# A change to a kernel

A Trainium2 kernel in Tile. Each change is traced through the code before it is run; then its result is given, and at the end why.

## The inputs

From the reference program:

~~~python
D_MODEL = 1024
BATCH = 1
SEQ = 2048
DEPTH = 1
HEAD_DIM = 64
CONV_WIDTH = D_MODEL // 2
CONV_GROUPS = CONV_WIDTH // HEAD_DIM
CONV_K = 3
LRU_WIDTH = D_MODEL
LRU_HEADS = LRU_WIDTH // HEAD_DIM
LRU_CONV_K = 4
LRU_C = 8.0
MIX_WIDTH = CONV_WIDTH + LRU_WIDTH
IN_COLS = 3 * CONV_WIDTH + 2 * LRU_WIDTH
D_FF = 4 * D_MODEL
EPS = 1e-6
kernel_name = "hymba_style_shortconv_rglru_block"
_drawn_inputs = setup_inputs
def setup_inputs(seed: int = 0) -> dict:
    key = jax.random.key(seed)
    ks = jax.random.split(key, 20)
    L = DEPTH
    nrm = jax.random.normal
    x = nrm(ks[0], (BATCH, SEQ, D_MODEL), jnp.float32)
    norm_mix_g = 1.0 + 0.02 * nrm(ks[1], (L, D_MODEL), jnp.float32)
    w_in = nrm(ks[2], (L, D_MODEL, IN_COLS), jnp.float32) * D_MODEL ** -0.5
    conv_w = nrm(ks[3], (L, CONV_K, CONV_WIDTH), jnp.float32) * CONV_K ** -0.5
    rnn_conv_w = nrm(ks[4], (L, LRU_CONV_K, LRU_WIDTH), jnp.float32) * LRU_CONV_K ** -0.5
    rnn_conv_b = 0.01 * nrm(ks[5], (L, LRU_WIDTH), jnp.float32)
    w_a = nrm(ks[6], (L, LRU_HEADS, HEAD_DIM, HEAD_DIM), jnp.float32) * HEAD_DIM ** -0.5
    b_a = 0.01 * nrm(ks[7], (L, LRU_WIDTH), jnp.float32)
    w_x = nrm(ks[8], (L, LRU_HEADS, HEAD_DIM, HEAD_DIM), jnp.float32) * HEAD_DIM ** -0.5
    b_x = 0.01 * nrm(ks[9], (L, LRU_WIDTH), jnp.float32)
    a_c = jax.random.uniform(ks[10], (L, LRU_WIDTH), jnp.float32, 0.9, 0.999)
    s = a_c ** (1.0 / LRU_C)
    lru_lambda = jnp.log(s) - jnp.log1p(-s)
    g_norm_conv = 1.0 + 0.02 * nrm(ks[11], (L, CONV_WIDTH), jnp.float32)
    g_norm_rnn = 1.0 + 0.02 * nrm(ks[12], (L, LRU_WIDTH), jnp.float32)
    w_out = nrm(ks[13], (L, MIX_WIDTH, D_MODEL), jnp.float32) * MIX_WIDTH ** -0.5
    norm_mlp_g = 1.0 + 0.02 * nrm(ks[14], (L, D_MODEL), jnp.float32)
    w_mlp_in = nrm(ks[15], (L, D_MODEL, D_FF), jnp.float32) * D_MODEL ** -0.5
    w_mlp_out = nrm(ks[16], (L, D_FF, D_MODEL), jnp.float32) * D_FF ** -0.5
    final_norm_g = 1.0 + 0.02 * nrm(ks[17], (D_MODEL,), jnp.float32)
    return {"x": x, "norm_mix_g": norm_mix_g, "w_in": w_in, "conv_w": conv_w,
            "rnn_conv_w": rnn_conv_w, "rnn_conv_b": rnn_conv_b,
            "w_a": w_a, "b_a": b_a, "w_x": w_x, "b_x": b_x,
            "lru_lambda": lru_lambda, "g_norm_conv": g_norm_conv,
            "g_norm_rnn": g_norm_rnn, "w_out": w_out, "norm_mlp_g": norm_mlp_g,
            "w_mlp_in": w_mlp_in, "w_mlp_out": w_mlp_out,
            "final_norm_g": final_norm_g}
def setup_inputs(seed=0):
    import zlib
    import numpy as np
    out = dict(_drawn_inputs(seed))
    spreads = {}
    factors = {'b_a': 28.086,
     'b_x': 21.869,
     'g_norm_conv': 82.129,
     'g_norm_rnn': 62.939,
     'norm_mlp_g': 13.776,
     'final_norm_g': 23.358}
    for name, (base, spread) in spreads.items():
        noise = np.random.default_rng([zlib.crc32(name.encode()), seed]).standard_normal(out[name].shape)
        drawn = base * np.exp(spread * noise) if base else spread * noise
        out[name] = __import__('jax').numpy.asarray(drawn.astype(out[name].dtype))
    for name, factor in factors.items():
        out[name] = (out[name] * factor).astype(out[name].dtype)
    return out
~~~

## The kernel

This version passes the check below. Parts that the changes do not touch are left out, as marked.

~~~python
from contextlib import ExitStack
import concourse.bass as bass
import concourse.tile as tile
from concourse import mybir
from concourse._compat import with_exitstack
from concourse.masks import make_identity
F32 = mybir.dt.float32
F32R = mybir.dt.float32r
AF = mybir.ActivationFunctionType
ALU = mybir.AluOpType
MUL, ADD, SUB, MAX = ALU.mult, ALU.add, ALU.subtract, ALU.max
P = 128
# ... lines 13 to 15 left out
TB = 512
NB = SEQ // TB
NT = TB // P
NLRU = 8
# ... lines 20 to 22 left out
NS = DFF // 512
# ... lines 24 to 33 left out
SOONER = 200
PERIOD = 4
# ... lines 36 to 38 left out
ORDER = (1, 2, 6, 5, 7, 3, 4)
def KEEP(u, n):
    return 3 <= u < n + 3
ROWS = [
    ("norm_mix_g", 8),
    ("conv_w", 12),
    ("rnn_conv_w", 32),
    ("rnn_conv_b", 8),
    ("b_a", 8),
    ("b_x", 8),
    ("b_x_swapped", 8),
# ... lines 50 to 68 left out
):
    nc = tc.nc
    V = nc.vector
# ... lines 72 to 77 left out
    cp = ctx.enter_context(tc.tile_pool(name="cp", bufs=1))
# ... lines 79 to 81 left out
    xp = ctx.enter_context(tc.tile_pool(name="xp", bufs=3))
    sp = ctx.enter_context(tc.tile_pool(name="sp", bufs=4))
    dp = ctx.enter_context(
        tc.tile_pool(name="dp", bufs=2, space=bass.MemoryType.DRAM)
    )
    psp = ctx.enter_context(
        tc.tile_pool(name="psp", bufs=4, space=bass.MemoryType.PSUM)
    )
    elsewhere = set()
    def temp(name, shape=(P, 2, TB), dt=F32):
        if name in elsewhere:
            return wp.tile(list(shape), dt, tag="w", name=name)
        return tp.tile(list(shape), dt, tag="t", name=name)
    def wtile(name, shape, dt=F32):
        return wp.tile(list(shape), dt, tag="w", name=name)
# ... lines 97 to 103 stand in the diff
        v = w[:, col : col + 256].rearrange("(k p) c -> p k c", p=P)
        return [v[:, 0:4, :], v[:, 4:8, :]], (P, 4, 256)
    def src_row(w, row):
        v = w[row : row + 256, :].rearrange("(j p) n -> p j n", p=P)
        return [v[:, 0:1, :], v[:, 1:2, :]], (P, 1, D)
    def src_quad(w, row):
        v = w[row : row + 512, :].rearrange("(h j p) n -> p h j n", p=P, j=2)
        return [
            v[:, i, :, 512 * c : 512 * c + 512] for i in range(2) for c in range(2)
        ], (P, 2, 512)
    units = []
    PAIRED = 2
    UNITS = ("x0", "g0", "x1", "c0", "g1", "x2", "v0", "g2", "x3", "b0", "g3", "c1", "v1", "b1")
    COLS = dict(x=COL_X, g=COL_G, c=COL_C, v=COL_V, b=COL_B)
    for b in range(NB):
        for nm in UNITS if b < PAIRED else ():
            units.append((nm, src_col(w_in, COLS[nm[0]] + 256 * int(nm[1]))))
        for pr in range(4):
            units.append(("oB%d" % pr, src_row(w_out, 512 + 256 * pr)))
        for pr in range(2):
            units.append(("oA%d" % pr, src_row(w_out, 256 * pr)))
# ... lines 125 to 128 left out
    def put_by(u, tiles):
        cache[units[u][0]] = []
        for part in tiles:
            row = []
            for t in part:
                d = dp.tile(list(t.shape), F32, name="d_w")
                nc.sync.dma_start(d, t.bitcast(F32))
                row.append(d)
            cache[units[u][0]].append(row)
# ... lines 138 to 140 left out
    def load_tiles(srcs, shape, name, new):
        tiles = []
        for s in srcs:
            r = new(name, shape)
            nc.sync.dma_start(r, s)
            tiles.append(r)
        return tiles
    def split_into(hi, lo, src, lo_engine=None):
        nc.scalar.copy(hi, src)
        return (lo_engine or V).tensor_tensor(lo, src, hi.bitcast(F32), SUB).ins
    def load_unit(u):
# ... lines 152 to 158 left out
        for hi_d, lo_d in zip(*cache[units[u][0]]):
            for to, d, nm in ((his, hi_d, "w_hi"), (los, lo_d, "w_lo")):
                t = wtile(nm, shape, F32R)
                made_at["sp"] = nc.sync.dma_start(t.bitcast(F32), d).ins
                to.append(t)
        splits[u] = (his, los)
    def split_unit(u, lo_engine=None):
# ... lines 166 to 172 left out
        for r in raws.pop(u):
# ... lines 174 to 176 left out
            his.append(hi)
            los.append(lo)
        splits[u] = (his, los)
    def take(nm, ahead=AHEAD, lo_engine=None):
# ... lines 181 to 191 left out
        return splits.pop(u)
    def passes(s, m):
        return [(s[0], m[0]), (s[0], m[1]), (s[1], m[0])]
    def mm_cols(ps, w, h, j, lo=0, hi=TB, ks=range(KD)):
        for k in ks:
            pl = passes(w, h)
            for i, (ws, hs) in enumerate(pl):
                nc.tensor.matmul(
                    ps[:, j, lo:hi],
                    ws[k // 4][:, k % 4, j * P : (j + 1) * P],
# ... lines 202 to 206 left out
    def col_unit(nm, h, ahead=AHEAD):
        if nm in made:
            return made.pop(nm)
        w = take(nm, ahead)
        if BG_UNITS <= cursor[0] < BG_UNITS + 9:
            for _ in range(BG_STEPS):
                step()
        ps = psum("ps_" + nm[0])
# ... lines 215 to 218 left out
    def mm_rows(ps, y, w, j, t, first, final):
        pl = passes(y, w)
        for i, (ys, ws) in enumerate(pl):
            for half in range(2):
                nc.tensor.matmul(
                    ps[:, half, :],
                    ys[:, j, t * P : (t + 1) * P],
                    ws[j][:, 0, half * 512 : (half + 1) * 512],
                    start=first and i == 0,
# ... lines 228 to 234 left out
    nc.scalar.copy(ones_r, ones_raw)
# ... lines 236 to 238 left out
    def load_x(b, ths=(0, 1)):
        for th in ths:
            for dh in range(2):
                r = temp("x")
                r0 = b * TB + th * 256
# ... lines 244 to 250 left out
    def load_xt(b, qs=range(4)):
        for q in qs:
            r = temp("xT")
            nc.sync.dma_start(
                r,
                x_t[q * 256 : q * 256 + 256, b * TB : b * TB + TB].rearrange(
# ... lines 257 to 262 left out
    def gain(src):
        g = temp("gain", (P, D))
        nc.sync.dma_start(g, src[None, :].broadcast_to([P, D]))
# ... lines 266 to 270 left out
    gates = []
    def split_gates(r):
# ... lines 273 to 275 left out
        gates[:] = hi, lo, 0
    gates_kept = []
    def keep_gates():
        for t in gates[:2]:
            d = dp.tile([P, NLRU, P], F32, name="d_gate")
            nc.sync.dma_start(d, t.bitcast(F32))
            gates_kept.append(d)
    def half_gates(k):
        n = NLRU // 2
        t = temp("gate_half", (P, 2, n, P), F32R)
        for i, d in enumerate(gates_kept):
            nc.sync.dma_start(t[:, i].bitcast(F32), d[:, n * k : n * k + n, :])
        gates[:] = t[:, 0], t[:, 1], n * k
    def start_w(u, i):
        srcs, shape = units[u][1]
        raws.setdefault(u, []).extend(load_tiles(srcs[i : i + 1], shape, "raw", wtile))
    nrows = sum(n for _, n in ROWS)
    prm = cp.tile([P, nrows], F32, name="prm")
    nc.sync.dma_start(prm, rows_t)
    for q in range(4):
        r = temp("xT")
        for i in range(2):
            k0 = 256 * q + 128 * i
            nc.sync.dma_start(r[:, i, :], x_t[k0 : k0 + P, 0:TB])
        xtt[0, q] = r
        if q % 2 == 0:
            raws.setdefault(0, []).append(wtile("raw", units[0][1][1]))
        ks = slice(2 * (q % 2), 2 * (q % 2) + 2)
# ... lines 304 to 310 left out
    nc.scalar.activation(warm, ones_raw[:, 0:1], AF.Sqrt)
    off = {}
    o = 0
    for nm, n in ROWS:
# ... lines 315 to 317 left out
    def rstd_of(dst, v, n):
# ... lines 319 to 321 left out
        V.tensor_scalar(a, v, 1.0 / D, EPS, MUL, ADD)
        root = nc.scalar.activation(s, a, AF.Sqrt)
        V.reciprocal(s, s)
        if n == 1:
            V.scalar_tensor_tensor(q, s, a, s, MUL, MUL)
# ... lines 327 to 329 left out
        V.tensor_scalar(q, q, -0.5, 1.5, MUL, ADD)
        V.tensor_mul(dst, s, q)
        return root.ins
    HALF = [slice(0, 512), slice(512, D)]
    def norm_tile(b, t, g):
        ss = small("ss")
        rs = small("rs")[:, 0:1]
        xs = temp("xs")
        for i in range(2):
            nc.scalar.activation(
                xs[:, i, :], x_half(b, t, i), AF.Square, accum_out=ss[:, i : i + 1]
# ... lines 341 to 343 left out
        for i, sl in enumerate(HALF):
            V.scalar_tensor_tensor(xs[:, i, :], x_half(b, t, i), rs, g[:, sl], MUL, MUL)
        return xs, root
    def squares(b, ts):
        s2 = [small("s2_%d" % i)[:, : len(ts)] for i in range(2)]
        for i in range(2):
            for k, t in enumerate(ts):
                xv = x_half(b, t, i)
                nc.scalar.activation(xv, xv, AF.Square, accum_out=s2[i][:, k : k + 1])
# ... lines 353 to 358 left out
    def diagonal(rs, n):
        hi = temp("diag_hi", (P, n, P), F32R)
        lo = temp("diag_lo", (P, n, P), F32R)
        for k in range(n):
            f = rs[:, k : k + 1]
            V.tensor_scalar(hi[:, k, :], ident, f, None, MUL)
            V.scalar_tensor_tensor(lo[:, k, :], ident, f, hi[:, k, :].bitcast(F32), MUL, SUB)
        return hi, lo
    def spread(diag, n, ps=None):
# ... lines 368 to 384 left out
    def to_h(xs, h, t, parts=1):
        ps = psum("tps", (P, KD, P))
# ... lines 387 to 397 left out
    with tc.manual_schedule(
        engines={nc.scalar.engine, nc.vector.engine, nc.tensor.engine}
    ):
        h = new_h()
        for _ in range(WARM):
            nc.tensor.matmul(start_x[:, 0, :P], ones_raw, ones_raw, start=True, stop=True)
        for _ in range(WARM):
# ... lines 405 to 466 left out
    def par(nm, i):
        return prm[:, off[nm] + i : off[nm] + i + 1]
    lam = prm[:, off["lru_lambda"] : off["lru_lambda"] + 8]
    L8 = [P, NLRU]
    sp4 = cp.tile(L8, F32, name="sp4")
    sp8 = cp.tile(L8, F32, name="sp8")
# ... lines 473 to 478 left out
        nc.scalar.activation(l_u, l_abs, AF.Exp, scale=-1.0)
    def softplus_end():
        l_d, l_w, l_w2, l_s = (cp.tile(L8, F32, name="l_" + n) for n in ("d", "w", "w2", "s"))
        stt = V.scalar_tensor_tensor
# ... lines 483 to 493 left out
    made_at = {}
    halo = cp.tile([P, NLRU, 3], F32, name="halo")
    haloc = cp.tile([P, NCONV, 2], F32, name="haloc")
    state = cp.tile([P, NLRU, 1], F32, name="state")
# ... lines 498 to 518 left out
    def stats(acc, n, nm, ps=None):
# ... lines 520 to 534 left out
    def lru_take(pr, psx, row=None):
        c0 = 2 * pr
# ... lines 537 to 544 left out
    def lru_conv(pr, xr_in):
        c0 = 2 * pr
        xr = temp("xr")
        for j in range(2):
            c = c0 + j
            V.tensor_scalar(
                xr[:, j, :],
                xr_in[:, j, 0:TB],
                par("rnn_conv_w", c),
                par("rnn_conv_b", c),
                MUL,
                ADD,
            )
            for k in range(1, 4):
                V.scalar_tensor_tensor(
                    xr[:, j, :],
                    xr_in[:, j, k : k + TB],
                    par("rnn_conv_w", 8 * k + c),
                    xr[:, j, :],
                    MUL,
                    ADD,
                )
        return xr
    def lru_split(xr):
        xr_hl = (temp("xr_hi", dt=F32R), temp("xr_lo", dt=F32R))
        made_at["xr_lo"] = split_into(*xr_hl, xr)
        return xr_hl
    def lru_gelu(pr, h, row=None):
# ... lines 573 to 580 left out
    def lru_gates(pr, xr, xr_hl, gs):
        c0 = 2 * pr
        r = temp("r")
        gi = temp("gi")
        for j in range(2):
            c = c0 + j
            pr_ = psum("psri")
            heads = (slice(0, 64), slice(64, P))
            for i, (ws, xsrc) in enumerate(passes(gates[:2], xr_hl)):
                for e, own in enumerate(heads):
                    nc.tensor.matmul(
                        pr_[:, e, :], ws[own, c - gates[2], :], xsrc[own, j, :], start=i == 0, stop=i == 2
                    )
            for e, own in enumerate(heads):
                other = heads[1 - e]
                nc.scalar.activation(
                    r[own, j, :], pr_[own, e, :], AF.Sigmoid, bias=par("b_a", c)[own]
                )
                nc.scalar.activation(
                    gi[own, j, :], pr_[other, e, :], AF.Sigmoid, bias=par("b_x_swapped", c)[other]
                )
        made_at["gx"] = V.tensor_mul(gi, gi, xr).ins
        v = temp("v")
        for j in range(2):
            c = c0 + j
            nc.scalar.activation(v[:, j, :], r[:, j, :], AF.Tanh, scale=sp4[:, c : c + 1])
        for j in range(2):
            c = c0 + j
            nc.scalar.activation(r[:, j, :], r[:, j, :], AF.Exp, scale=sp8[:, c : c + 1])
        return r, gi, v, gs
    def lru_scan(pr, st, acc):
        c0 = 2 * pr
        r, gi, v, s = st
        V.scalar_tensor_tensor(v, r, 1.0, v, ADD, MUL)
        V.tensor_scalar(r, v, 1.0, None, ADD)
        V.scalar_tensor_tensor(v, v, 2.0, v, ADD, MUL)
        nc.scalar.activation(v, v, AF.Sqrt, scale=-1.0)
        V.tensor_mul(gi, gi, v)
        for j in range(2):
            c = c0 + j
            V.tensor_tensor_scan(
                v[:, j, :], r[:, j, :], gi[:, j, :], state[:, c, :], MUL, ADD
            )
        nc.gpsimd.tensor_copy(state[:, c0 : c0 + 2, :], v[:, :, TB - 1 : TB])
        return (v, acc) if s is None else lru_out(v, s, acc)
# ... lines 626 to 628 left out
    def conv_c(pr, h, row2=None):
        psc = col_unit("c%d" % pr, h)
        gc = temp("gc")
# ... lines 632 to 636 left out
    def conv_v(pr, h, gc, row=None):
        c0 = 2 * pr
        psv = col_unit("v%d" % pr, h)
        cv = wide("cv", 2)
# ... lines 641 to 647 left out
    def conv_taps(c0, cv):
        u = temp("u")
        for j in range(2):
            c = c0 + j
            V.tensor_scalar(u[:, j, :], cv[:, j, 0:TB], par("conv_w", c), None, MUL)
            for k in range(1, 3):
                V.scalar_tensor_tensor(
                    u[:, j, :],
                    cv[:, j, k : k + TB],
                    par("conv_w", 4 * k + c),
                    u[:, j, :],
                    MUL,
                    ADD,
                )
        return u
# ... lines 663 to 675 left out
    def split_new(src, new, nm, lo_engine=None):
# ... lines 677 to 681 left out
    class Up:
        def __init__(self, s, by_act=False):
            self.s = s
            self.by_act = by_act
            self.ready = {}
            self.t = {}
# ... lines 688 to 701 left out
        def sums(self, i):
            tt = V.tensor_tensor
# ... lines 704 to 711 left out
        def prepare(self, i):
            src = {1: "a11", 2: "a12", 6: "s2", 5: "a21", 7: "s3", 3: "a12", 4: "a22"}[i]
            self.ready[i] = split_new(getattr(self, src), wtile, "w")
        def multiply(self, i, H):
            w = self.ready.pop(i)
            if i in (1, 2, 5):
                ps = psum("up")
                if i == 1:
                    self.x = ps
                elif i == 2:
                    self.y = ps
                else:
                    self.w = ps
            elif i == 3:
                ps = self.w
            else:
                ps = self.x
            pl = passes(w, H[i])
            for j in range(2):
                for k in range(4):
                    for n, (ws, hs) in enumerate(pl):
                        nc.tensor.matmul(
                            ps[:, j, :],
                            ws[:, k, j * P : (j + 1) * P],
                            hs(k),
                            start=i in (1, 2, 5) and k == 0 and n == 0,
                            stop=k == 3 and n == len(pl) - 1,
                            skip_group_check=i not in (1, 2, 5),
                        )
        def drain(self, i, Z):
# ... lines 742 to 745 left out
            def square(t):
                if self.s < 3 or self.by_act:
                    nc.scalar.activation(t, t, AF.Relu)
                    nc.scalar.activation(t, t, AF.Square)
                else:
                    V.scalar_tensor_tensor(t, t, 0.0, t, MAX, MUL)
            def keep(nm, t):
                Z[self.s, nm] = spill("z", t)
            tt = V.tensor_tensor
# ... lines 755 to 787 left out
    class Down:
        def __init__(self, s):
            self.s = s
            self.ready = {}
            self.z = {}
            self.b = {}
            self.t = {}
# ... lines 795 to 806 left out
        def sums(self, a):
            tt = V.tensor_tensor
# ... lines 809 to 821 left out
        def multiply(self, i, a):
            z, w = self.ready.pop((i, a))
            if a == 0 and i in (1, 2, 5):
                ps = [psum("dn") for _ in range(2)]
                if i == 1:
                    self.x = ps
                elif i == 2:
                    self.y = ps
                else:
                    self.w = ps
            ps = {2: "y", 5: "w", 3: "w"}.get(i, "x")
            ps = getattr(self, ps)
            pl = passes(z, w)
            for t in range(NT):
                for p in range(2):
                    for n, (zs, ws) in enumerate(pl):
                        nc.tensor.matmul(
                            ps[t // 2][:, t % 2, :],
                            zs[:, p, t * P : (t + 1) * P],
                            ws[:, p, :],
                            start=i in (1, 2, 5) and a == 0 and p == 0 and n == 0,
                            stop=a == 1 and p == 1 and n == len(pl) - 1,
                            skip_group_check=i not in (1, 2, 5),
                        )
# ... lines 846 to 863 left out
        def drain(self, i, b):
            def add(b, dh, ps):
                for th in range(2):
                    V.tensor_add(xt[b, th, dh], ps[th], xt[b, th, dh])
            if i == 1:
                add(b, 0, self.x)
            elif i == 2:
                add(b, 0, self.y)
            elif i == 6:
                add(b, 1, self.x)
            elif i == 5:
                add(b + 1, 1, self.w)
            elif i == 7:
                add(b + 1, 1, self.x)
            elif i == 3:
                add(b, 1, self.w)
            elif i == 4:
                add(b + 1, 0, self.x)
    class Finish:
        def __init__(self, b, dh):
            self.b, self.dh = b, dh
            self.ss = [small("fs_%d" % i) for i in range(2)]
            self.rs = small("fs_r")
        def square(self, t, dh, junk):
            nc.scalar.activation(
                junk, x_half(self.b, t, dh), AF.Square, accum_out=self.ss[dh][:, t : t + 1]
            )
        def first(self):
            self.g = gain(final_norm_g)
            self.junk = temp("sq")
            for t in range(NT):
                xv = x_half(self.b, t, self.dh)
                self.square(t, self.dh, self.junk[:, self.dh])
                V.tensor_mul(xv, xv, self.g[:, HALF[self.dh]])
            V.tensor_scalar(self.ss[self.dh], self.ss[self.dh], 1.0 / D, EPS, MUL, ADD)
        def add(self, t, ps):
            dh = 1 - self.dh
            if ps is not None:
                V.tensor_add(x_half(self.b, t, dh), ps, x_half(self.b, t, dh))
            self.square(t, dh, self.junk[:, dh])
        def factors(self, t0, n):
            dh = 1 - self.dh
            tt = slice(t0, t0 + n)
# ... lines 907 to 909 left out
            rs = self.rs[:, tt]
            if n == 1:
                V.scalar_tensor_tensor(
                    a, self.ss[dh][:, tt], 1.0 / D, self.ss[self.dh][:, tt], MUL, ADD
                )
            else:
                V.tensor_scalar(a, self.ss[dh][:, tt], 1.0 / D, None, MUL)
                V.tensor_add(a, a, self.ss[self.dh][:, tt])
            nc.scalar.activation(s, a, AF.Sqrt)
            V.reciprocal(s, s)
            if n == 1:
                V.scalar_tensor_tensor(q, s, a, s, MUL, MUL)
# ... lines 922 to 924 left out
            V.tensor_scalar(q, q, -0.5, 1.5, MUL, ADD)
            V.tensor_mul(rs, s, q)
        def rows(self, t0, n):
            dh = 1 - self.dh
            for t in range(t0, t0 + n):
                rs = self.rs[:, t : t + 1]
                r0 = self.b * TB + t * P
                xv = x_half(self.b, t, self.dh)
                nc.scalar.activation(xv, xv, AF.Copy, scale=rs)
                nc.sync.dma_start(outf[r0 : r0 + P, HALF[self.dh]], xv)
                xv = x_half(self.b, t, dh)
                V.scalar_tensor_tensor(xv, xv, rs, self.g[:, HALF[dh]], MUL, MUL)
                nc.sync.dma_start(outf[r0 : r0 + P, HALF[dh]], xv)
        def tiles(self, other):
# ... lines 939 to 942 left out
            def take_tile(t, ps):
                self.add(t, ps)
                if t == 0:
                    other.factors(0, NT)
                if t in (0, 2):
                    other.rows(t, 2)
                if held:
                    end(held.pop())
                held.append(t)
                if t == NT - 1:
                    end(held.pop())
            return take_tile
    bcs = [cp.tile([P, TB], F32, name="bcs%d" % i) for i in range(2)]
    factors = {}
    nxt = {}
    def next_part(b, n, ps=None):
        nxt = factors.setdefault(b, {})
        if n == 0:
            nxt["s2"] = [small("s2_%d%d" % (b == NB - 1, i)) for i in range(2)]
        if n < 4:
            th, dh = n // 2, n % 2
            r = temp("xq")
            r0 = b * TB + th * 256
# ... lines 966 to 971 left out
            for k in range(2):
                c = 2 * th + k
                nc.scalar.activation(
                    r[:, k], r[:, k], AF.Square, accum_out=nxt["s2"][dh][:, c : c + 1]
                )
        elif n == 4:
            nxt["rs"] = norm_rows(nxt["s2"], NT)
        elif n == 6:
            nxt["diag"] = diagonal(nxt["rs"], NT)
        elif n == 8:
            nc.scalar.copy(bcs[b == NB - 1], spread(nxt["diag"], NT, ps))
# ... lines 983 to 986 left out
    def next_split(b, q, lo_engine=None):
        ks = slice(2 * q, 2 * q + 2)
        split_into(nxt["h"][0][:, ks], nxt["h"][1][:, ks], xtt[b, q], lo_engine)
    def mixers(b, h, early=None):
# ... lines 991 to 994 left out
        accA = accB = None
        ysB, ysA = [None] * 4, [None] * 2
        row = row2 = None
        if b == 0:
            row, row2 = (row0[:, j : j + 1, :].broadcast_to([P, 2, TB]) for j in range(2))
        xr = lru_conv(0, lru_take(0, col_unit("x0", h), row))
        if early:
            early()
        xs = lru_split(xr)
        if b == 0:
            with tc.issue_after(made_at["xr_lo"]):
# ... lines 1006 to 1009 left out
        x_in = lru_take(1, col_unit("x1", h), row)
        gc = conv_c(0, h, row2)
        part(0)
        part(1)
        st = lru_gates(0, xr, xs, gs)
        xr = lru_conv(1, x_in)
        ysB[0], accB = lru_scan(0, st, accB)
        xs = lru_split(xr)
        gs = lru_gelu(1, h, row)
        x_in = lru_take(2, col_unit("x2", h), row)
        part(2)
        part(3)
        u = conv_v(0, h, gc, row)
        st = lru_gates(1, xr, xs, gs)
        xr = lru_conv(2, x_in)
        ysB[1], accB = lru_scan(1, st, accB)
        xs = lru_split(xr)
        gs = lru_gelu(2, h, row)
        x_in = lru_take(3, col_unit("x3", h), row)
        part(4)
        ysA[0], accA = conv_b(0, h, accA, u)
        st = lru_gates(2, xr, xs, gs)
        xr = lru_conv(3, x_in)
        ysB[2], accB = lru_scan(2, st, accB)
        xs = lru_split(xr)
        gs = lru_gelu(3, h, row)
        gc = conv_c(1, h, row2)
        st = lru_gates(3, xr, xs, gs)
        ysB[3], accB = lru_scan(3, st, accB)
        fold(accB)
        part(6)
        load_x(b)
        yB = split_y(ysB[0], "g_norm_rnn", 0)
        u = conv_v(1, h, gc, row)
        y1 = split_y(ysB[1], "g_norm_rnn", 2)
        ysA[1], accA = conv_b(1, h, accA, u)
        return ysA, [yB, y1] + ysB[2:], accA, accB
    def conv_stats(acc):
        fold(acc)
        return stats(acc, 512, "A")
    HALVES = {
        "x0": ("x0", "x1"), "x1": ("x2", "x3"), "g0": ("g0", "g1"), "g1": ("g2", "g3"),
        "c": ("c0", "c1"), "v": ("v0", "v1"), "b": ("b0", "b1"),
    }
    PORDER = ("x0", "g0", "x1", "g1", "c", "v", "b")
    sums_of = {}
    in_mlp = []
    def prepare_sums():
        tt = V.tensor_tensor
        W = [P, 4, 256]
        def load(nm, f, k):
            t = xp.tile(W, F32, tag="x", name="w_in") if in_mlp else temp("w_in", W)
# ... lines 1062 to 1064 left out
        def split(src):
            hi = temp("sum_hi", W, F32R)
            split_into(hi, src.bitcast(F32R), src)
            return hi
        def put(nm, i, hi, src):
            row = []
            for t in (hi.bitcast(F32), src):
                d = dp.tile(W, F32, name="d_sum")
                nc.sync.dma_start(d, t)
                row.append(d)
            sums_of[nm, i] = row
        for nm in PORDER:
# ... lines 1077 to 1081 left out
            tt(s3, a11, a21, SUB)
            tt(a21, a21, a22, ADD)
            yield
            tt(a11, a21, a11, SUB)
            hi = split(s3)
            yield
            put(nm, 7, hi, s3)
            a12 = load(nm, 0, 1)
            hi = split(a21)
            yield
            put(nm, 5, hi, a21)
            tt(a12, a12, a11, SUB)
            yield
            hi = split(a11)
            yield
            put(nm, 6, hi, a11)
            hi = split(a12)
            yield
            put(nm, 3, hi, a12)
            yield
    def step():
        with tc.issue_after(made_at["sp"]):
            next(background, None)
    class In(Up):
        def load(self, i):
            if (self.s, i) in sums_of:
                ds = sums_of[self.s, i]
            else:
                f, k = {1: (0, 0), 2: (0, 1), 4: (1, 1)}[i]
                ds = [part[k] for part in cache[HALVES[self.s][f]]]
            row = []
            for d, nm in zip(ds, ("w_hi", "w_lo")):
                t = wtile(nm, (P, 4, 256), F32R)
                nc.sync.dma_start(t.bitcast(F32), d)
                row.append(t)
            self.ready[i] = tuple(row)
    def mixers2(b, H, rest):
        elsewhere.update(("xr", "xr_hi", "xr_lo", "r", "gi", "gc", "bq"))
        ins = {nm: In(nm) for nm in PORDER}
# ... lines 1121 to 1141 stand in the diff
            a = acc[0][:, n, :]
            if acc[1][n]:
                V.tensor_add(a, a, q[:, 0, :])
                V.tensor_add(a, a, q[:, 1, :])
            else:
                V.tensor_add(a, q[:, 0, :], q[:, 1, :])
# ... lines 1148 to 1164 stand in the diff
                t = x_in[pr, n] = wide("xr_in", 3)
                return t[:, :, 3:]
# ... lines 1167 to 1196 stand in the diff
            elif kind == "v":
                g = gc.pop((pr, n))
                if t is None:
                    t = new(kind, pr, n)
# ... lines 1201 to 1213 stand in the diff
                    t = new(kind, pr, n)
# ... lines 1215 to 1226 stand in the diff
                p.t[f, n] = new(kind, 2 * k + f, n)
                nc.scalar.copy(p.t[f, n], p.w if i == 5 else p.x)
# ... lines 1229 to 1243 stand in the diff
                ins[seq[m][0]].load(seq[m][1])
            if n < 0:
                continue
# ... lines 1247 to 1258 stand in the diff
                load_unit(cursor[0])
                load_x(b, (0,))
            if nm == last and i == 4:
                load_x(b, (1,))
        halves = [[acc[0][:, n : n + 1, :] for n in range(2)] for acc in (accA, accB)]
        return yA, [ready + yB[0][2:], yB[1]], *halves
    def w_out_rows(b, ysB, accB, during, late=None):
        po = [psum("po") for _ in range(NT)]
        held = []
        for pr in range(4):
            w = take("oB%d" % pr, ahead=1 if pr == 1 else OUT_AHEAD)
            y = ysB[pr]
            if pr < 2:
                y2 = ysB[pr + 2]
                if b >= PAIRED:
# ... lines 1274 to 1277 left out
            for t in range(NT):
                if pr < 2 and t == 3:
                    held.append((y, w))
# ... lines 1281 to 1287 left out
            if pr == 1:
                if b + 1 <= PAIRED:
                    next_part(b + 1, 8, po[3][:, 0, :])
                rB = stats(accB, D, "B", po[3][:, 1, 0:NT])
                for n, (y, w) in enumerate(held):
# ... lines 1293 to 1295 left out
        for t in range(NT):
            for dh in range(2):
                xv = x_half(b, t, dh)
                V.scalar_tensor_tensor(xv, po[t][:, dh], rB[:, t : t + 1], xv, MUL, ADD)
    def turn(xs, t, r, ps=None):
        if ps is None:
            ps = psum("tps", (P, KD, P))
        for k in range(KD):
            nc.tensor.transpose(ps[:, k, :], xs[:, k // 4, k % 4 * P : (k % 4 + 1) * P], ident)
        for q in range(4):
            nc.scalar.copy(r[q][:, :, t * P : (t + 1) * P], ps[:, 2 * q : 2 * q + 2, :])
    def w_out_conv(b, ysA, rA, ahead, after, held=1, between=None):
        gmlp = gain(norm_mlp_g[0])
        ws = [take("oA0", ahead=ahead), take("oA1", ahead=0)]
        ys = [
            y if isinstance(y, tuple) else split_y(y, "g_norm_conv", 2 * pr)
            for pr, y in enumerate(ysA)
        ]
        xs = []
        for t in range(NT):
            po = psum("po")
            for pr in range(2):
                for j in range(2):
                    mm_rows(po, ys[pr], ws[pr], j, t, pr == 0 and j == 0, pr == 1 and j == 1)
            if between and t == 1:
                between()
            for dh in range(2):
                xv = x_half(b, t, dh)
                V.scalar_tensor_tensor(xv, po[:, dh], rA[:, t : t + 1], xv, MUL, ADD)
            n_xs, root = norm_tile(b, t, gmlp)
            xs.append(n_xs)
# ... lines 1327 to 1329 left out
            if t and t - 1 < NT - held:
                with tc.issue_after(root):
                    after(t - 1, xs[t - 1])
        return xs
    background = prepare_sums()
    keep_x = {}
    H = {}
    hs = {}
    def operand(i, tiles):
        H[i] = tuple((lambda k, n=n: tiles[n][k // 2][:, k % 2, :]) for n in range(2))
        return tiles
    def new_operand(i):
        return operand(i, [[temp("H%d" % i, dt=F32R) for _ in range(2)] for _ in range(2)])
# ... lines 1343 to 1346 left out
    def first_operands():
        r = []
        for i in (1, 2):
            w = hp.tile([P, 2, 4, TB], F32R, tag="h", name="H%d" % i)
            operand(i, [[w[:, n, 2 * q : 2 * q + 2] for q in range(2)] for n in range(2)])
            r.append(w)
        return r
    def split_first(ws, n, src):
        i, q = n // 2, n % 2
        ks = slice(2 * q, 2 * q + 2)
        split_into(ws[i][:, 0, ks], ws[i][:, 1, ks], src)
# ... lines 1358 to 1371 left out
    for b in range(0, NB, 2):
        if b < PAIRED:
            ysA, ysB, accA, accB = mixers(b, h)
# ... lines 1375 to 1380 left out
            w_out_rows(b, ysB, accB, during)
            raw0 = [temp("raw0") for _ in range(4)]
            xs = w_out_conv(b, ysA, conv_stats(accA), 2, lambda t, xs: turn(xs, t, raw0))
            h = nxt["h"]
            h0 = []
            keep_gates()
            def early():
                turn(xs[-1], NT - 1, raw0)
                h0.extend(spill("h0", r) for r in raw0)
            ysA, ysB, accA, accB = mixers(b + 1, h, early)
        else:
            xr0, xr1, xt2 = hs["r"]
            def rest(n):
                if n == 0:
                    half_gates(0)
                    split_pair(5, xr0[:2])
# ... lines 1397 to 1403 stand in the diff
            def during(pr):
                if pr > 1:
                    ysA.append(split_y(refill("y", yA2[0][pr - 2]), "g_norm_conv", 2 * pr - 4))
            w_out_rows(b, yB2[0], acc2[0], during)
            ysB = [refill("y", d) for d in yB2[1][:2]]
            load_x(b + 1)
            raw0 = [temp("raw0") for _ in range(4)]
            ysB = [split_y(y, "g_norm_rnn", 2 * pr) for pr, y in enumerate(ysB)] + yB2[1][2:]
            xs = w_out_conv(b, ysA, stats(rA2[0], 512, "A"), 2, lambda t, xs: turn(xs, t, raw0))
            ysA = [refill("y", d) for d in yA2[1]]
            accA, accB = rA2[1], acc2[1]
        ups = [Up(s, b < PAIRED) for s in range(NS)]
        r0 = []
        r1 = []
        def during(pr):
# ... lines 1419 to 1425 left out
        if b >= PAIRED:
            late = lambda ps, xs=xs: turn(xs[-1], NT - 1, raw0, ps)
        w_out_rows(b + 1, ysB, accB, during, late)
        rA = conv_stats(accA) if b < PAIRED else stats(accA, 512, "A")
        r1 = [temp("r1") for _ in range(4)]
        t2 = [temp("T2") for _ in range(2)]
        h56 = []
        def rest(t, xs):
            turn(xs, t, r1)
            if t == 0:
                h56.extend((new_operand(6), new_operand(5)))
            sl = slice(t * P, (t + 1) * P)
# ... lines 1438 to 1443 left out
        with tc.manual_schedule(engines={nc.tensor.engine}):
            xs = w_out_conv(b + 1, ysA, rA, 1, rest, 2)
            Z = {}
            in_mlp.append(b)
            seq = [(s, i) for s in range(3) for i in ORDER[:2]]
            seq += [(s, i) for s in range(3) for i in ORDER[2:]]
            seq += [(s, i) for s in range(3, NS) for i in ORDER]
            downs = [Down(s) for s in range(NS // 2)]
            for n in range(-LEAD1, len(seq)):
                m = n + LEAD1
                if m < len(seq):
                    ups[seq[m][0]].prepare(seq[m][1])
                m = n + SUMS1
                if 0 <= m < len(seq):
                    ups[seq[m][0]].sums(seq[m][1])
# ... lines 1459 to 1463 left out
                s, i = seq[n]
                ups[s].multiply(i, H)
                if s == NS - 1 and i in (3, 4):
                    downs[0].prepare(1, i - 3)
                ups[s].drain(i, Z)
                if n == 0:
                    ups[2].load((0,))
                if n < 2:
                    rest(NT - 2 + n, xs[NT - 2 + n])
# ... lines 1473 to 1475 left out
                if b < PAIRED and BG_FROM <= n < len(seq) - 9 and i != 3:
# ... lines 1477 to 1499 left out
            seq = [(s, i, a) for s in range(NS // 2) for i in ORDER for a in range(2)]
            fetched = 5
            for n in range(-LEAD2, len(seq)):
                m = n + LEAD2
                if m < len(seq):
                    s, i, a = seq[m]
# ... lines 1506 to 1511 left out
                for at, bb, dh in ((1, b, 1), (3, b + 1, 1), (9, b + 1, 0)):
                    if n == at:
# ... lines 1514 to 1517 left out
                while fetched < min(n + LEAD2 + 3, len(seq)):
                    s, i, a = seq[fetched]
                    downs[s].fetch(i, a, Z)
                    fetched += 1
                s, i, a = seq[n]
                end = s == NS // 2 - 1
                if not (end and i == 4):
                    downs[s].multiply(i, a)
                    if a == 1:
                        downs[s].drain(i, b)
                elif a == 1:
# ... lines 1529 to 1546 left out
                if end and (i, a) == (5, 0):
                    ends = [Finish(b, 0), Finish(b + 1, 1)]
                    ends[0].first()
                if end and (i, a) == (3, 1):
                    for t in range(NT):
                        ends[0].add(t, None)
                if end and (i, a) == (7, 1):
                    ends[1].first()
        if more:
            xr0, xr1 = ([xtt[b + 2 + n, q] for q in range(4)] for n in range(2))
            xt2 = [temp("T2") for _ in range(2)]
# ... lines 1558 to 1564 left out
def kernel(**inputs):
# ... lines 1566 to 1571 left out
    arrays, args = {}, []
    def rows(name):
        if name == "b_x_swapped":
            return inputs["b_x"].reshape(-1, 2, P // 2)[:, ::-1].reshape(-1, P)
        return inputs[name].reshape(-1, P)
    def gate_w():
        both = [_np.asarray(inputs[n]).reshape(NLRU, 2, P // 2, P // 2) for n in ("w_a", "w_x")]
        heads = [
# ... lines 1580 to 1582 left out
        return _np.concatenate(heads, axis=1).transpose(1, 0, 2).reshape(P, -1)
    made = {
        "x_t": lambda: inputs["x"][0].T,
        "rows_t": lambda: _np.concatenate([rows(n) for n, _ in ROWS]).T,
        "gate_w": gate_w,
    }
    for name in _INS:
# ... lines 1590 to 1592 left out
        args.append(nc.dram_tensor(f"in_{name}_dram", a.shape, _mybir.dt.from_np(a.dtype), kind="ExternalInput").ap())
    for i, (shape, dtype) in enumerate(_OUTS):
        dt = _mybir.dt.from_np(_np.dtype(dtype))
        args.append(nc.dram_tensor(f"out_{i}_dram", shape, dt, kind="ExternalOutput").ap())
    with _tile.TileContext(nc) as tc:
        block_kernel(tc, *args)
    r = _run(nc, [arrays], core_ids=[0])
    return r.results[0]["out_0_dram"]
~~~

## The check

Each version is built for the chip and then run in the instruction-level simulator with its race detector on. The run must end, and the outputs must be finite and agree with the reference within bounds. A version can fail by a data race, a semaphore race, a deadlock, NaN or inf, wrong values, a read of memory that it has not written, or a refusal by the build. The simulator fills memory that was never written with NaN and refuses most reads of bytes that still belong to an earlier tile. Tile gives a tile its slot at its first write; tiles of one tag take their slots in the order in which the code first writes them, while other ready work may be reordered; a deadlock over slots is found when the kernel is built.

## Change 1, to the kernel above

~~~diff
--- before.py
+++ after.py
@@ -97,7 +97,7 @@
     def psum(name, shape=(P, 2, TB)):
         return psp.tile(list(shape), F32, tag="ps", name=name)
     def wide(name, extra):
-        return xp.tile([P, 2, TB + extra], F32, tag="x", name=name)
+        t_ = xp.tile([P, 2, TB + extra], F32, tag="x", name=name); print("WIDE", name, t_.name if hasattr(t_,"name") else t_); return t_
     def small(name):
         return sp.tile([P, NT], F32, tag=name, name=name)
     def src_col(w, col):
@@ -1121,21 +1121,18 @@
         seq = [(nm, i) for nm in PORDER[:2] for i in ORDER[:2]]
         seq += [(nm, i) for nm in PORDER[:2] for i in ORDER[2:]]
         seq += [(nm, i) for nm in PORDER[2:] for i in ORDER]
-        last = PORDER[-1]
-        x_in, begun, v_of, s_of, gc, us = {}, {}, {}, {}, {}, {}
+        step_of = {key: n for n, key in enumerate(seq)}
+        x_in, v_of, s_of, gc, us = {}, {}, {}, {}, {}
         accA, accB = [], []
         yA = [[None] * 2 for _ in range(2)]
         yB = [[None] * 4 for _ in range(2)]
-        def begin(pr, n):
-            xr = lru_conv(pr, x_in.pop((pr, n)))
-            with tc.issue_after(made_at["gx"]):
-                begun[pr, n] = xr, lru_split(xr)
-        def chain(pr, n):
-            xr, xs = begun.pop((pr, n))
-            st = lru_gates(pr, xr, xs, None)
-            v_of[pr, n], _ = lru_scan(pr, st, None)
-        def add_rows(acc, n, y, q):
-            made_at["sq"] = nc.scalar.activation(q, y, AF.Square).ins
+        stt, ts, tt = V.scalar_tensor_tensor, V.tensor_scalar, V.tensor_tensor
+        todo = {}
+        def at(n, fn, *args):
+            todo.setdefault(min(n, len(seq) - 1), []).append((fn, *args))
+        def square(y, q):
+            return nc.scalar.activation(q, y, AF.Square).ins
+        def add_rows(acc, n, q):
             if not acc:
                 acc.append(temp("acc"))
                 acc.append([False] * 2)
@@ -1148,17 +1145,105 @@
                 acc[1][n] = True
         def spill_y(y):
             d = dp.tile(list(y.shape), F32, name="d_y")
-            with tc.issue_after(made_at["sq"]):
-                nc.scalar.dma_start(d, y)
+            nc.scalar.dma_start(d, y)
             return d
-        def out(pr, n):
-            v, s = v_of.pop((pr, n)), s_of.pop((pr, n))
-            V.tensor_mul(s, v, s)
-            add_rows(accB, n, s, v)
-            yB[n][pr] = spill_y(s)
+        class Chain:
+            def __init__(self, pr, n):
+                self.key, self.c0 = (pr, n), 2 * pr
+            def conv(self, j):
+                src = x_in[self.key] if j == 0 else x_in.pop(self.key)
+                if j == 0:
+                    self.xr = temp("xr")
+                c = self.c0 + j
+                o = self.xr[:, j, :]
+                ts(o, src[:, j, 0:TB], par("rnn_conv_w", c), par("rnn_conv_b", c), MUL, ADD)
+                for k in range(1, 4):
+                    stt(o, src[:, j, k : k + TB], par("rnn_conv_w", 8 * k + c), o, MUL, ADD)
+            def split(self):
+                self.hl = lru_split(self.xr)
+            def gates(self, j):
+                if j == 0:
+                    self.r, self.gi = temp("r"), temp("gi")
+                c = self.c0 + j
+                ps = psum("psri")
+                heads = (slice(0, 64), slice(64, P))
+                for i, (ws, xsrc) in enumerate(passes(gates[:2], self.hl)):
+                    for e, own in enumerate(heads):
+                        nc.tensor.matmul(
+                            ps[:, e, :],
+                            ws[own, c - gates[2], :],
+                            xsrc[own, j, :],
+                            start=i == 0,
+                            stop=i == 2,
+                        )
+                for e, own in enumerate(heads):
+                    other = heads[1 - e]
+                    nc.scalar.activation(
+                        self.r[own, j, :], ps[own, e, :], AF.Sigmoid, bias=par("b_a", c)[own]
+                    )
+                    nc.scalar.activation(
+                        self.gi[own, j, :], ps[other, e, :], AF.Sigmoid,
+                        bias=par("b_x_swapped", c)[other],
+                    )
+            def tanh(self):
+                self.v = temp("v")
+                for j in range(2):
+                    c = self.c0 + j
+                    nc.scalar.activation(
+                        self.v[:, j, :], self.r[:, j, :], AF.Tanh, scale=sp4[:, c : c + 1]
+                    )
+                V.tensor_mul(self.gi, self.gi, self.xr)
+            def decay(self):
+                r, v = self.r, self.v
+                for j in range(2):
+                    c = self.c0 + j
+                    nc.scalar.activation(r[:, j, :], r[:, j, :], AF.Exp, scale=sp8[:, c : c + 1])
+                stt(v, r, 1.0, v, ADD, MUL)
+                ts(r, v, 1.0, None, ADD)
+                stt(v, v, 2.0, v, ADD, MUL)
+            def scan(self):
+                v, c0 = self.v, self.c0
+                nc.scalar.activation(v, v, AF.Sqrt, scale=-1.0)
+                V.tensor_mul(self.gi, self.gi, v)
+                for j in range(2):
+                    V.tensor_tensor_scan(
+                        v[:, j, :], self.r[:, j, :], self.gi[:, j, :], state[:, c0 + j, :], MUL, ADD
+                    )
+                nc.gpsimd.tensor_copy(state[:, c0 : c0 + 2, :], v[:, :, TB - 1 : TB])
+                v_of[self.key] = v
+            def out(self):
+                pr, n = self.key
+                s, v = s_of.pop(self.key), v_of[self.key]
+                V.tensor_mul(s, v, s)
+                square(s, v)
+                yB[n][pr] = spill_y(s)
+            def add(self):
+                add_rows(accB, self.key[1], v_of.pop(self.key))
+        chains = [Chain(m // 2, m % 2) for m in range(8)]
+        for m, ch in enumerate(chains):
+            c = PERIOD * (m + 2)
+            for n, fn, *args in (
+                (c - 4, ch.conv, 0),
+                (c - 4 if m == 3 else c - 3, ch.conv, 1),
+                (c + 1, ch.gates, 1),
+                (c + 1, ch.tanh),
+                (c + 2, ch.decay),
+                (c + 5, ch.add),
+            ):
+                at(n, fn, *args)
+        for m, ch in enumerate(chains):
+            c = PERIOD * (m + 2)
+            todo.setdefault(c, []).insert(0, (ch.gates, 0))
+            todo.setdefault(c - 1, []).insert(0, (ch.split,))
+            at(c + 3, ch.scan)
+            todo.setdefault(c + 4, []).insert(1, (ch.out,))
+        def gelu(key):
+            nc.scalar.activation(s_of[key], s_of[key], AF.Gelu_apprx_tanh)
+        for n, key in ((4, (0, 0)), (14, (0, 1)), (14, (1, 1)), (27, (2, 0)), (30, (2, 1)), (30, (3, 1))):
+            at(n, gelu, key)
         def with_halo(t, hal, c0, n):
             m = hal.shape[2]
-            nc.scalar.copy(t[:, :, 0:m], hal[:, c0 : c0 + 2, :])
+            nc.gpsimd.tensor_copy(t[:, :, 0:m], hal[:, c0 : c0 + 2, :])
             nc.gpsimd.tensor_copy(hal[:, c0 : c0 + 2, :], t[:, :, TB : TB + m])
         def new(kind, pr, n):
             if kind == "x":
@@ -1167,30 +1252,31 @@
             if kind == "g":
                 t = s_of[pr, n] = temp("s")
             elif kind == "c":
-                t = gc[pr, n] = temp("gc" if n else "gc0")
+                if (pr, n) == (0, 0):
+                    t = gc[pr, n] = wide("gc_x", 0)
+                else:
+                    t = gc[pr, n] = temp("gc" if n else "gc0")
             elif kind == "v":
                 t = x_in[pr, n] = wide("cv", 2)
                 return t[:, :, 2:]
             else:
                 t = x_in[pr, n] = temp("bq")
             return t
-        def complete(kind, k, f, n, t, ps):
+        def complete(at_n, kind, k, f, n, t, ps):
             pr = 2 * k + f
+            keys = [(pr, n)] if f == 0 or n == 0 else []
+            if f == 1 and n == 0:
+                keys.append((pr, 1))
             if kind == "x":
                 if t is None:
                     t = new(kind, pr, n)
                     nc.scalar.copy(t, ps)
-                with_tail = [(pr, n)] if f == 0 or n == 0 else []
-                if f == 1 and n == 0:
-                    with_tail.append((pr, 1))
-                for key in with_tail:
+                for key in keys:
                     with_halo(x_in[key], halo, 2 * pr, n)
             elif kind == "g":
                 if t is None:
                     t = new(kind, pr, n)
                     nc.scalar.activation(t, ps, AF.Gelu_apprx_tanh)
-                else:
-                    nc.scalar.activation(t, t, AF.Gelu_apprx_tanh)
             elif kind == "c":
                 if t is None:
                     nc.scalar.copy(new(kind, pr, n), ps)
@@ -1201,13 +1287,12 @@
                     V.tensor_mul(t, ps, g)
                 else:
                     V.tensor_mul(t, t, g)
-                keys = [(pr, n)] if f == 0 or n == 0 else []
-                if f == 1 and n == 0:
-                    keys.append((pr, 1))
                 for key in keys:
                     cv = x_in.pop(key)
                     with_halo(cv, haloc, 2 * pr, n)
-                    us[key] = conv_taps(2 * pr, cv)
+                    def taps(key=key, cv=cv):
+                        us[key] = conv_taps(2 * pr, cv)
+                    todo.setdefault(at_n, []).append((taps,))
             else:
                 u = us.pop((pr, n))
                 if t is None:
@@ -1215,12 +1300,13 @@
                     V.tensor_mul(u, ps, u)
                 else:
                     V.tensor_mul(u, t, u)
-                add_rows(accA, n, u, t)
+                square(u, t)
                 yA[n][pr] = spill_y(u)
-        def drain(p, kind, k, i):
+                at(at_n + 1, add_rows, accA, n, t)
+        def drain(at_n, p, kind, k, i):
             part = {1: (0, 0), 2: (0, 0), 6: (0, 1), 3: (0, 1), 5: (1, 1), 7: (1, 1)}
             if i == 4:
-                complete(kind, k, 1, 0, None, p.x)
+                complete(at_n, kind, k, 1, 0, None, p.x)
                 return
             f, n = part[i]
             if i in (1, 6, 5):
@@ -1229,15 +1315,8 @@
             else:
                 t = p.t[f, n]
                 V.tensor_add(t, {2: p.y if i == 2 else None, 7: p.x, 3: p.w if i == 3 else None}[i], t)
-                complete(kind, k, f, n, t, None)
-        todo = {}
-        def at(n, fn, *args):
-            todo.setdefault(min(n, len(seq) - 1), []).append((fn, *args))
-        for m in range(8):
-            key, first = (m // 2, m % 2), PERIOD * (m + 1)
-            at(first + PERIOD, chain, *key)
-            at(first, begin, *key)
-            at(first + PERIOD + 2, out, *key)
+                complete(at_n, kind, k, f, n, t, None)
+        last = PORDER[-1]
         for n in range(-IN_AHEAD, len(seq)):
             m = n + IN_AHEAD
             if m < len(seq):
@@ -1247,12 +1326,14 @@
             nm, i = seq[n]
             k = int(nm[1]) if nm[0] in "xg" else 0
             p = ins[nm]
-            p.multiply(i, H)
-            with tc.high_priority(SOONER):
-                drain(p, nm[0], k, i)
-            for fn, *args in todo.get(n, ()):
+            print("STEP", n, nm, i); p.multiply(i, H)
+            drain(n, p, nm[0], k, i)
+            pieces = todo.pop(n, [])
+            for fn, *args in pieces:
                 fn(*args)
             rest(n)
+            for fn, *args in todo.pop(n, ()):
+                fn(*args)
             if nm == last and i == 7:
                 ready = [split_y(refill("y", yB[0][pr]), "g_norm_rnn", 2 * pr) for pr in range(2)]
             if nm == last and i == 3:
@@ -1397,7 +1478,9 @@
                 if n == 22:
                     half_gates(1)
                 later_operands(n + 3, xr0, xr1, xt2)
-            with tc.manual_schedule(engines={nc.tensor.engine}):
+            with tc.manual_schedule(
+                engines={nc.tensor.engine, nc.scalar.engine, nc.vector.engine}
+            ):
                 yA2, yB2, rA2, acc2 = mixers2(b, H, rest)
             elsewhere.clear()
             ysA = []
~~~

### Trace

1. The diff, in its order.
- `wide`: same tile, pool `xp`, tag "x", shape [P, 2, TB+extra], plus a print.
- `begin`, `chain` and `out` become class `Chain` with pieces `conv`, `split`, `gates`, `tanh`, `decay`, `scan`, `out`, `add`, put in `todo` by step number.
- `add_rows` no longer squares; `square` does. `spill_y` loses its `issue_after`.
- `gelu` for i in (2, 7, 3) completions is moved to fixed steps 4, 14, 27, 30.
- `with_halo` copies the halo on gpsimd instead of scalar.
- The first `gc` tile moves to `wide("gc_x", 0)`, tag "x".
- `complete` and `drain` take `at_n`; `conv_taps` and the `accA` add are deferred through `todo`.
- The main loop drops `high_priority`, prints, and runs `todo` twice.
- `mixers2` now runs under `manual_schedule` for tensor, scalar and vector, where before it was tensor alone.

2. Step numbers. `seq` starts with x0/1, x0/2, g0/1, g0/2 (0 to 3). Then x0 with 6,5,7,3,4 takes 4 to 8, and g0 takes 9 to 13. x1 in `ORDER` (1,2,6,5,7,3,4) takes 14 to 20, g1 21 to 27, c 28 to 34, v 35 to 41, b 42 to 48. There are 49 steps.

3. Names and keys. Is each new read preceded by a writer under that name? `s_of[0, 0]` is completed at step 3 and gelu'd at 4. `s_of[0, 1]` is completed at 12 (g0/3) and gelu'd at 14, while `out` of m=1 runs at 12+4 = 16. `x_in[0, 0]` gets its halo at step 1 and `conv` reads it at 4. `x_in[0, 1]` is completed at 7 and read at 8. `x_in[1, 0]` and `x_in[1, 1]` get halos at 8 and are read at 12 and 16. These bindings hold.

4. Engine legality. `with_halo` on gpsimd touches `halo` (pool `cp`) and a tile of `xp`, both SBUF, so the Trainium skill's PSUM page rule that GpSimd cannot access PSUM is respected. `tensor_copy` was already used there for the reverse direction. Nothing illegal here.

5. Slots of tag "x". The pool is `xp = ... bufs=3`. Each "x" unit takes four wide tiles. `drain` runs `new` at i=1 for (2k,0), at i=6 for (2k,1), at i=5 for (2k+1,1), and `complete` runs `new` at i=4 for (2k+1,0). The readers that free a tile are the `conv` pieces: `(c - 4, ch.conv, 0)` and `(c - 4 if m == 3 else c - 3, ch.conv, 1)` with `c = PERIOD * (m + 2)`, PERIOD 4.
- m=0, key (0,0): conv at 4 and 5.
- m=1, key (0,1): 8 and 9.
- m=2, key (1,0): 12 and 13.
- m=3, key (1,1): 16 and 16.
- m=4, key (2,0): 20 and 21.
- m=5, key (2,1): 24 and 25.
- m=6, key (3,0): 28 and 29.
- m=7, key (3,1): 32 and 33.

6. First trips. Step 0 gives X00, step 4 X01, step 5 X11: three slots. Step 8 asks for X10; X00's last read is conv 1 at step 5, earlier in vector order, so a slot comes free. Live after: X01, X11, X10. X01 goes at 9, X10 at 13.

7. Middle trip. Step 14 writes X20 (live: X11, X20). Step 16 writes X21 in its drain (live: X11, X20, X21). Both convs of X11 run at 16, so X31 at step 17 (x1/5) gets that slot. Live: X20, X21, X31. All three slots are full from then.

8. Step 20, x1/4. `drain` calls `complete(at_n, kind, k, 1, 0, None, p.x)`, and there `t = new(kind, pr, n)` then `nc.scalar.copy(t, ps)`. This is the first write of X30, a fourth tile. Which tile frees next? X20, whose readers are conv 0 at step 20 and conv 1 at step 21; X21 follows at 25 and X31 at 33. So the scalar copy at step 20 waits for vector work that is written in step 21. That alone is not a cycle if vector can reach conv 1 without later scalar work.

9. Can vector reach it? Vector in step 20 holds `out` of m=2, whose `V.tensor_mul(s, v, s)` needs only the scan of step 19 and the gelu of (1,0) at step 13, and then conv 0 of m=4. Those run. Now `todo[21]` in the order of its filling:
- m=2 puts `(c + 5, ch.add)` = 21.
- m=3 puts `(c + 1, ch.gates, 1)` and `(c + 1, ch.tanh)` = 21.
- m=4 puts conv 1 = 21.

The later second loop inserts only at c, c-1, c+4 and appends at c+3, that is residues 0 and 3 modulo 4, so step 21 is untouched by it. Conv 1 of X20 therefore comes last of these four on vector.

10. What stands before it. `add` runs `add_rows(accB, 0, v)`, whose `V.tensor_add` reads `q`, written by `square(s, v)` on scalar in `out` of m=2, which is in `todo[20]`. `todo[20]` runs after `drain(20)`, so that square is behind the X30 copy in scalar order. Also `tanh` of m=3 has `V.tensor_mul(self.gi, self.gi, self.xr)`, and `gi` is written by scalar sigmoids of gates 0 (step 20) and gates 1 (step 21), again behind the X30 copy.

11. The cycle closes: scalar copy into X30 waits for the slot of X20; the slot waits for conv 1 of (2,0) on vector; vector holds it behind the add and the `gi` multiply; both wait for scalar instructions behind the copy. Could a reorder escape? Scalar and vector are now in `manual_schedule(engines={nc.tensor.engine, nc.scalar.engine, nc.vector.engine})`, so the written order is kept. Before the change those two engines were free, and `begin` at step 20 could go ahead of the blocked copy; that escape has been removed.

12. Could another slot be free? The only "x" tiles live are X20, X21, X31, each with reads to come. `xp` has no other slot, and its `w_in` use in `prepare_sums` would only occupy more. The special case `m == 3` covers step 17 alone; nothing does the same for m=4 at step 20.

13. The rest, briefly. `gc_x` adds another "x" claimant at step 28, which can only tighten the pool. The deferred `conv_taps` are run by the second `todo.pop(n, [])` in the same step, so `us` is set before the b unit. Capacities of `tp` and `wp` are in left-out lines, so those tags cannot be counted.

14. Weighing. The cycle of steps 8 to 11 follows from printed lines alone and holds in any schedule that keeps scalar and vector order. It is met when the build assigns slots, ahead of any race or numerical result. The forecast is a slot deadlock at the write of the (3,0) x tile.

Verdict before the run: it deadlocks (chance of passing: 4 in 100).

### Result

The version deadlocked.

~~~text
DeadlockException: Deadlock detected!
Tile xr_in_9496 (needed by I-9498, InstTensorCopy from kernel.py::1246) is waiting for a slot of tag 'x' of pool 'xp' (bufs=3); all of that tag's slots are held by xr_in_9241, xr_in_9319, xr_in_9376.
Tile up_9580 (needed by I-9581, InstMatmult from kernel.py::733) is waiting for a slot of tag 'ps' of pool 'psp' (bufs=4); all of that tag's slots are held by psri_9504, psri_9557, up_9216, up_9528.
If the tiles on a line above must be live at the same time, raise bufs= for their tag or give some of them another tag.
  line 1680, in kernel: with _tile.TileContext(nc) as tc:
~~~

## Trying a fix

Steps 8 to 11 found it: `xr_in_9496` is the (3,0) tile of step 20; `xr_in_9241`, the (2,0) tile, holds the needed slot until `conv` 1 in step 21. `up_9580` is only a follower. That piece must precede the vector work needing later scalar results.

~~~diff
--- before.py
+++ after.py
@@ -1225,5 +1225,5 @@
             for n, fn, *args in (
                 (c - 4, ch.conv, 0),
-                (c - 4 if m == 3 else c - 3, ch.conv, 1),
+                (c - 4 if m in (3, 4) else c - 3, ch.conv, 1),
                 (c + 1, ch.gates, 1),
                 (c + 1, ch.tanh),
~~~

Step 20 then holds both halves of the (2,0) convolution. On vector they stand with only the multiply of `out`, fed by step 19, so the slot frees while the scalar copy waits. Counting tag "x" through `gc_x` and the four `cv` tiles never needs a fourth slot. The tile `xr` already starts in step 20, so no pool grows. The left-out sizes of `tp` and `wp` may hide another deadlock. Chance of passing: 66 in 100.

The patched version deadlocked.

~~~text
DeadlockException: Deadlock detected!
Tile xr_in_9496 (needed by I-9498, InstTensorCopy from kernel.py::1246) is waiting for a slot of tag 'x' of pool 'xp' (bufs=3); all of that tag's slots are held by xr_in_9241, xr_in_9319, xr_in_9376.
Tile up_9580 (needed by I-9581, InstMatmult from kernel.py::733) is waiting for a slot of tag 'ps' of pool 'psp' (bufs=4); all of that tag's slots are held by psri_9504, psri_9561, up_9216, up_9532.
If the tiles on a line above must be live at the same time, raise bufs= for their tag or give some of them another tag.
  line 1680, in kernel: with _tile.TileContext(nc) as tc:
~~~

### A second try, on top of the first

The first try fell short: the same (3,0) tile waits, and only the later ids moved, by the four instructions of `conv` 1 now in step 20. The cause missed tag "w". `elsewhere` holds "xr", "r" and "gi", so all three share it. Step 20 runs `gates` 0 of (1,1) first, then `conv` 0 of (2,0). The tiles of `r` and `gi` stand just before `psri_9504`, and scalar sigmoids write them behind the copy into `xr_in_9496`. Tile keeps first writes of one tag in code order, so `xr` cannot get its slot before them, and vector never frees `xr_in_9241`. Both `conv` pieces must stand ahead of `gates` 0. Sorting step 20 does that without holding `xr` for another step.

~~~diff
--- before.py
+++ after.py
@@ -1238,4 +1238,5 @@
             at(c + 3, ch.scan)
             todo.setdefault(c + 4, []).insert(1, (ch.out,))
+        todo[step_of["x1", 4]].sort(key=lambda e: e[0] != chains[4].conv)
         def gelu(key):
             nc.scalar.activation(s_of[key], s_of[key], AF.Gelu_apprx_tanh)
~~~

Step 20 becomes `conv` 0, `conv` 1, `gates` 0, `out`. The new `xr` no longer follows `r` and `gi` in tag "w", and neither `conv` reads a later scalar result, so vector can free the (2,0) tile under the waiting copy. The three "w" tiles were all live in this step already, so the peak is unchanged. Unprinted slot counts may still bring a deadlock later in the pass, or a fault the first one hid. Chance of passing: 77 in 100.

The patched version passed the check.

The patched version was not run on a chip. The pass confirms both moves together, and no run tested the sort alone. It cures the fault and keeps the change, giving up `conv` 1's later place and `gates` 0's lead in step 20. The first forecast's "so the slot frees while the scalar copy waits" is false: the rerun still held it. In the second cause, "only the later ids moved" overstates: `up_9580` kept its id. "Both `conv` pieces must stand ahead of `gates` 0" is too strong as well. Only `conv` 0 makes a first write in tag "w". `conv` 1 writes the same `xr`, and `gates` 0 puts no work on vector, so by the printed order `conv` 1 only had to leave its place behind the vector work of step 21.

## Why change 1 failed

Two waits close on the same copy. The one that the trace gives, `conv` 1 behind `add` and the `gi` multiply, follows from the printed order, but the first rerun shows that removing it is not enough. The other stops vector already at `conv` 0, through the order of first writes within tag "w".

The rules that decide are of the check: a tile takes its slot at its first write, and tiles of one tag are first written in code order. A tile can thus wait for another of its tag although its own inputs are ready.

Before the change scalar and vector were not manually scheduled. The sigmoids that first write `r` and `gi` could then go ahead of a copy without a slot, and the convolutions could go ahead of other vector work. The fixed order took away both ways out.

On a chip. The build stops while the instructions are being ordered, so no program exists and nothing reaches a chip.

The trace in hindsight. The forecast of a slot deadlock at the (3,0) tile was right, and the held tiles match step 7's three. Steps 8, 10 and 11 give one real wait, but not the first place where vector stops.

Step 9 is false at "and then conv 0 of m=4": the failing `todo[20]` is `gates` 0 of chain 3, `conv` 0 of chain 4, then `out` of chain 2. It is also false at "Those run": `conv` 0 cannot write `xr` before `r` and `gi` are first written. This matters, since a repair made on step 9's word failed.

Step 13 is false at "run by the second `todo.pop(n, [])`": `drain` appends `taps` before `pieces = todo.pop(n, [])`, so the first pop runs them. The patched version keeps `gc_x` in tag "x" and passes. Step 13 left `tp` and `wp` uncounted because their lines are left out; the messages name neither pool, yet the order of first writes within tag "w" of `wp` mattered.

To carry over. When engines are put under a fixed order, check each first write that must wait for a slot: the read that frees the slot must not stand, on its own engine, behind work that needs, directly or through others, an instruction written after the waiting one on the waiting one's engine. Count as such work also a first write whose tag has an earlier tile that is first written by an instruction held back in this way.
